# A change to a kernel

A Trainium2 kernel in Tile. Each change is traced through the code before it is run; then its result is given, and at the end why.

## The inputs

From the reference program:

~~~python
D_MODEL = 1024
BATCH = 1
SEQ = 1024
DEPTH = 2
HEAD_DIM = 64
DSW_GROUPS = ((128, 1), (512, 4), (2048, 16))
DSW_HEADS_PER_GROUP = 4
DSW_HEADS = DSW_HEADS_PER_GROUP * len(DSW_GROUPS)
SB_HEADS = D_MODEL // (4 * HEAD_DIM)
W_A = DSW_HEADS * HEAD_DIM
W_B = SB_HEADS * HEAD_DIM
OUT_A = DSW_HEADS_PER_GROUP * HEAD_DIM
OUT_B = W_B
N_IN = 3 * W_A + 3 * W_B + 2 * D_MODEL
BLOCK = 128
D_FF = 2816
CONV_WIDTH = 3
RMS_EPS = 1e-6
kernel_name = "hybrid_dilated_stickbreaking_gated_block"
_drawn_inputs = setup_inputs
def setup_inputs(seed: int = 0) -> dict:
    key = jax.random.key(seed)
    ks = jax.random.split(key, 12)
    f32 = jnp.float32
    x = jax.random.normal(ks[0], (BATCH, SEQ, D_MODEL), f32)
    norm1 = 1.0 + 0.05 * jax.random.normal(ks[1], (DEPTH, D_MODEL), f32)
    w_in = jax.random.normal(ks[2], (DEPTH, D_MODEL, N_IN), f32) * D_MODEL ** -0.5
    b_gate = 0.01 * jax.random.normal(ks[3], (DEPTH, 2 * D_MODEL), f32)
    w_br = jax.random.normal(ks[4], (DEPTH, OUT_A + OUT_B, D_MODEL), f32) * OUT_A ** -0.5
    w_o = jax.random.normal(ks[5], (DEPTH, D_MODEL, D_MODEL), f32) * D_MODEL ** -0.5
    norm2 = 1.0 + 0.05 * jax.random.normal(ks[6], (DEPTH, D_MODEL), f32)
    w_up = jax.random.normal(ks[7], (DEPTH, D_MODEL, 2 * D_FF), f32) * D_MODEL ** -0.5
    conv_w = jax.random.normal(ks[8], (DEPTH, CONV_WIDTH, D_FF), f32) * CONV_WIDTH ** -0.5
    conv_b = 0.01 * jax.random.normal(ks[9], (DEPTH, D_FF), f32)
    w_down = jax.random.normal(ks[10], (DEPTH, D_FF, D_MODEL), f32) * D_FF ** -0.5
    norm_f = 1.0 + 0.05 * jax.random.normal(ks[11], (D_MODEL,), f32)
    return {"x": x, "norm1": norm1, "w_in": w_in, "b_gate": b_gate, "w_br": w_br, "w_o": w_o,
            "norm2": norm2, "w_up": w_up, "conv_w": conv_w, "conv_b": conv_b, "w_down": w_down,
            "norm_f": norm_f}
def setup_inputs(seed=0):
    import zlib
    import numpy as np
    out = dict(_drawn_inputs(seed))
    spreads = {}
    factors = {'b_gate': 25.687, 'conv_b': 7.577}
    for name, (base, spread) in spreads.items():
        noise = np.random.default_rng([zlib.crc32(name.encode()), seed]).standard_normal(out[name].shape)
        drawn = base * np.exp(spread * noise) if base else spread * noise
        out[name] = __import__('jax').numpy.asarray(drawn.astype(out[name].dtype))
    for name, factor in factors.items():
        out[name] = (out[name] * factor).astype(out[name].dtype)
    return out
~~~

## The kernel

This version passes the check below. Parts that the changes do not touch are left out, as marked.

~~~python
import concourse.bass as bass
import concourse.tile as tile
from concourse import mybir
from concourse._compat import with_exitstack
from concourse.masks import make_identity
F32 = mybir.dt.float32
F32R = mybir.dt.float32r
I32 = mybir.dt.int32
BF16 = mybir.dt.bfloat16
AF = mybir.ActivationFunctionType
ALU = mybir.AluOpType
PSUM = bass.MemoryType.PSUM
DRAM = bass.MemoryType.DRAM
P = 128
T = 1024
D = 1024
KD = D // P
HF = 512
DFF = 2816
NF = DFF // P
W_A = 768
OFF_QA, OFF_KA, OFF_VA = 0, W_A, 2 * W_A
OFF_QB, OFF_KB, OFF_VB = 2304, 2560, 2816
OFF_G = 3072
SCALE = 0.125
FAR = 1e30
SLOPES = [2.0 ** (-8.0 * h / 12) for h in range(1, 13)]
EPS = 1e-6
# ... lines 29 to 34 stand in the diff
    return ap.bitcast(F32)
@with_exitstack
def trunk_kernel(ctx, tc, x, norm1, w_in, b_gate, w_br, w_o, norm2, w_up, conv_w, conv_b, w_down, norm_f, out, depth=None, probe=None):
    nc = tc.nc
    act, dve, pe, pool = nc.scalar, nc.vector, nc.tensor, nc.gpsimd
    depth = depth or norm1.shape[0]
    xin, yout = x[0], out[0]
    cp = ctx.enter_context(tc.tile_pool(name="cp", bufs=1))
    sb = ctx.enter_context(tc.tile_pool(name="sb", bufs=1))
    ps = ctx.enter_context(tc.tile_pool(name="ps", bufs=2, space=PSUM))
    dr = ctx.enter_context(tc.tile_pool(name="dr", bufs=1, space=DRAM))
    ident = cp.tile([P, P], F32, name="ident")
    make_identity(nc, ident)
# ... lines 48 to 56 left out
    def masks():
        t = [sb.tile([P, 256], F32, tag="pt", bufs=PT, name=f"msk{i}") for i in range(3)]
        pool.memset(t[0][:, 0:P], 0.0)
        pool.affine_select(t[0][:, 0:P], t[0][:, 0:P], [[-1, P]], ALU.is_gt, -FAR, base=0, channel_multiplier=1)
        dve.tensor_copy(mask_b, t[0][:, 0:P])
        pool.iota(t[1], [[-1, 256]], base=P, channel_multiplier=1, allow_small_or_imprecise_dtypes=True)
        pool.affine_select(t[1], t[1], [[-1, 256]], ALU.is_ge, FAR, base=P, channel_multiplier=1)
        pool.affine_select(t[2], t[1], [[1, 256]], ALU.is_ge, FAR, base=0, channel_multiplier=-1)
        dve.tensor_copy(base0, t[2])
        rem = sb.tile([P, 256], I32, tag="pt", bufs=PT, name="rem")
        pool.iota(rem, [[-1, 256]], base=256, channel_multiplier=1)
        dve.tensor_scalar(rem, rem, 3, None, ALU.bitwise_and)
        dve.tensor_copy(t[0], rem)
        dve.tensor_scalar(t[0], t[0], FAR, None, ALU.mult)
        dve.tensor_tensor(base2, t[1], t[0], ALU.add)
    g1 = cp.tile([P, 1, KD], F32, name="g1")
    g2 = cp.tile([P, 1, KD], F32, name="g2")
    bg = cp.tile([P, 1, 16], F32, name="bg")
    cw = cp.tile([P, 3, NF], F32, name="cw")
# ... lines 76 to 90 stand in the diff
    df = [dr.tile([4, T], F32, name=f"df{i}") for i in range(2)]
    def bank(tag, name):
        return ps.tile([P, 512], F32, tag=tag, name=name)
    def small(name, dtype=F32):
        return sb.tile([P, 512], dtype, tag="pt", bufs=PT, name=name)
    def big(name, dtype=F32):
        return sb.tile([P, 2, T], dtype, tag="e8", bufs=6, name=name)
    def split(hi, lo, src):
        act.copy(hi, src)
        dve.tensor_tensor(lo, src, f32(hi), ALU.subtract)
    def weights(src, cols):
        per = 512 // cols
        got = []
        src = src.rearrange("(k p) n -> p k n", p=P)
        for r in range(0, KD, per):
            raw = sb.tile([P, per, cols], F32, tag="wr", bufs=NRAW, name="w_raw")
            nc.sync.dma_start(raw, src[:, r : r + per, :])
            hi = sb.tile([P, per, cols], F32R, tag="wh", bufs=4, name="w_hi")
            lo = sb.tile([P, per, cols], F32R, tag="wl", bufs=4, name="w_lo")
            split(hi, lo, raw)
            got += [(hi[:, i, :], lo[:, i, :]) for i in range(per)]
        return got
    def product(o, pairs, first=True, last=True):
        n = len(pairs)
        quantum = 2 * 512 // o.shape[-1]
        for i, ((lh, ll), (rh, rl)) in enumerate(pairs):
            pe.matmul(o, lh, rh, start=(first and i == 0), stop=False)
            pe.matmul(o, lh, rl, start=False, stop=False)
            pe.matmul(o, ll, rh, start=False, stop=(last and i == n - 1))
            if i % quantum == quantum - 1 and i < n - 1:
                yield
    def drive(side, main, ratio, lead=0):
        due = 0.0
        for _ in range(lead):
            next(main, 0)
        for _ in side:
            due += ratio
            while due >= 1.0:
                due -= 1.0
                if next(main, 0) == 0:
# ... lines 131 to 153 stand in the diff
                self.now = None
        def advance(self, rate):
            self.due += rate
            while self.due >= 1.0:
                self.due -= 1.0
                if not self.step():
                    self.due = 0.0
        def until(self, names):
            while not set(names) <= self.done:
                assert self.step(), (names, self.done)
        def finish(self):
# ... lines 165 to 170 stand in the diff
                sc, micro = make()
                for f in sc:
                    f()
                    dense.advance(rate)
                dense.done.add(name + "s")
            dense.until(rest)
# ... lines 177 to 187 stand in the diff
                if pending and set(pending[1]) <= dense.done:
# ... lines 189 to 194 stand in the diff
                if nxt and j >= at:
                    nxt.pop(0)()
                    at += gap
                    if not nxt:
                        dense.done.add(items[i + 1][0] + "s")
# ... lines 200 to 206 stand in the diff
            if nxt:
                for f in nxt:
                    f()
                    dense.advance(rate)
                dense.done.add(items[i + 1][0] + "s")
            micro = nmicro
    H = [[None, None], [None, None]]
    def h_part(n, k):
        return H[n][0][:, k, :], H[n][1][:, k, :]
    def new_h(n):
        H[n] = [
            sb.tile([P, KD, HF], F32R, tag=f"hh{n}", name=f"hh{n}"),
            sb.tile([P, KD, HF], F32R, tag=f"hl{n}", name=f"hl{n}"),
        ]
    X = [None, None]
    def new_x(n):
        X[n] = sb.tile([P, KD, HF], F32, tag=f"x{n}", name=f"x{n}")
    ACC = [None, None]
    def norm_add(n, e):
        if e == 0:
            ACC[n] = sb.tile([P, 2, HF], F32, tag="ql", bufs=2, name="nrm")
        acc, sq = ACC[n][:, 0, :], ACC[n][:, 1, :]
        act.activation(sq if e else acc, X[n][:, e, :], AF.Square)
        if e:
            pool.tensor_tensor(acc, acc, sq, ALU.add)
    def norm(n, gain):
        acc = ACC[n][:, 0, :]
        ss = sb.tile([P, 8], F32, tag="ss", bufs=2, name="ss")
        tot = bank("t", "nrm_t")
        for c in range(4):
            pe.matmul(tot[:, c : c + 1], acc[:, c * P : (c + 1) * P], ones, start=True, stop=True, skip_group_check=True)
        yield
        act.activation(ss[:, 0:4], tot[:, 0:4], AF.Sqrt, bias=eps[:, 0:1], scale=1.0 / D)
        dve.reciprocal(ss[:, 4:8], ss[:, 0:4])
        rb = bank("t", "nrm_b")
        for c in range(4):
            pe.matmul(rb[:, c * P : (c + 1) * P], ss[:, 4 + c : 5 + c].to_broadcast([P, P]), ident, start=True, stop=True, skip_group_check=True)
        yield
        new_h(n)
        for e in range(KD):
            hf = small("hf")
            dve.scalar_tensor_tensor(hf, X[n][:, e, :], gain[:, e : e + 1], rb, ALU.mult, ALU.mult)
            hi, lo = H[n][0][:, e, :], H[n][1][:, e, :]
            act.copy(hi, hf)
            (pool if e % 2 else dve).tensor_tensor(lo, hf, f32(hi), ALU.subtract)
            if e < KD - 1:
# ... lines 253 to 260 stand in the diff
                t = 2 * m + j
                n, c = t // 4, t % 4
                tok = slice(c, HF, 4) if tiled else slice(c * P, (c + 1) * P)
                pairs = []
                for k in range(KD):
                    hh, hl = h_part(n, k)
                    pairs.append(((hh[:, tok], hl[:, tok]), w[k]))
                yield from product(o[:, j * 256 : (j + 1) * 256], pairs)
                if j == 0:
                    yield
            ov = o.rearrange("p (j h c) -> p j h c", j=2, h=4)
            vv = vt[:, 2 * m : 2 * m + 2, :, :]
            act.copy(vv[:, :, :, 0:64], ov)
            dve.tensor_tensor(vv[:, :, :, 64:128], ov, f32(vv[:, :, :, 0:64]), ALU.subtract)
            yield
    def view(t, tiled, n):
        if tiled:
            return t.rearrange("p (r n j) -> p n r j", r=4, n=2)[:, n, :, :]
        return t[:, n * HF : (n + 1) * HF]
    def grid(o, tiled):
        return o.rearrange("p (j r) -> p r j", r=4) if tiled else o
    def keys_half(kt, w, n, tiled):
        o = bank("ps", "k_ps")
        yield from product(o, [(w[k], h_part(n, k)) for k in range(KD)])
        og = grid(o, tiled)
        ka, kb = view(kt[:, 0, :], tiled, n), view(kt[:, 1, :], tiled, n)
        act.copy(ka[0:64], og[0:64])
        act.copy(kb[64:128], og[64:128])
        dve.tensor_tensor(ka[64:128], og[0:64], f32(ka[0:64]), ALU.subtract)
        dve.tensor_tensor(kb[0:64], og[64:128], f32(kb[64:128]), ALU.subtract)
        yield
    def queries_half(q, w, n, tiled, scale):
        qt, ql = q
        o = bank("ps", "q_ps")
        yield from product(o, [(w[k], h_part(n, k)) for k in range(KD)])
        og = grid(o, tiled)
        qa, qb, qv = (view(a, tiled, n) for a in (qt[:, 0, :], qt[:, 1, :], ql))
        for q2, src in ((qa, og[0:64]), (qb, og[64:128])):
            act.mul(q2[0:64], src, scale)
            act.mul(q2[64:128], src, scale)
        dve.scalar_tensor_tensor(qv[0:64], og[0:64], scale, f32(qa[0:64]), ALU.mult, ALU.subtract)
# ... lines 302 to 321 stand in the diff
    def scores(o, s, q, k, qs, ks):
        qt, ql = q
        r = slice(64 * s, 64 * s + 64)
        pe.matmul(o, qt[:, s, qs], k[:, s, ks], start=True, stop=False, skip_group_check=True)
        pe.matmul(o, ql[r, qs], k[r, s, ks], start=False, stop=True, skip_group_check=True)
    def parts(src, n, name):
        hi, lo = small(name + "h", F32R), small(name + "l", F32R)
        with tc.high_priority(offset=AHEAD):
            split(hi[:, :n], lo[:, :n], src[:, :n])
        return hi, lo
    def fold(dst, o):
        n = o.shape[-1]
        tmp = small("fold")
        with tc.high_priority(offset=AHEAD):
            act.copy(tmp[0:64, :n], o[64:128, :])
            dve.tensor_tensor(dst, o[0:64, :], tmp[0:64, :n], ALU.add)
    def stick_item(pr, s, qp):
        if "ob" not in R:
            R["ob"] = big("ob")
        q, k, vt, ob = R["qb", pr], R["kb", pr], R["vb"], R["ob"]
        hd = 2 * pr + s
        rows, st, shared = {}, {}, {}
        def score(a):
            i = 2 * qp + a
            L = P * (i + 1)
            bt = rows[a] = sb.tile([P, T], F32, tag="p4", bufs=4, name="beta")
# ... lines 348 to 363 left out
        def turn(kb):
            tp = bank("t", "sb_t")
            todo = blocks(kb)
# ... lines 367 to 389 left out
    def near_item(pr, s):
        if s == 0:
            R["st0", pr] = sb.tile([P, 2, 2, 8], F32, tag="st0", bufs=2, name="st0")
        if "on" not in R:
            R["on"] = big("on")
        q, k, vt, on, st = R["q0", pr], R["k0", pr], R["v0"], R["on"], R["st0", pr]
        slot = 2 * pr + s
        got, shared = {}, {}
        def score(m):
# ... lines 399 to 402 left out
                got[m // 2] = sb.tile([P, T], F32, tag="p4", bufs=4, name="p0")
            z = bank("s", "z0")
            todo = []
# ... lines 406 to 416 left out
        def turn(i, some):
            tp = bank("t", "t0")
# ... lines 419 to 425 left out
        def apply(i, some, n, first, last):
# ... lines 427 to 442 left out
            if last:
                fold(on[64 * s : 64 * s + 64, pr, n * HF : (n + 1) * HF], o)
                if s == 1 and n == 1:
                    tp = bank("t", "st0_t")
                    pe.transpose(tp[0:32, 0:P], st.rearrange("p a s b -> p (a s b)"), ident)
                    row = sb.tile([32, P], F32, tag="pt", bufs=PT, name="st0_r")
                    act.copy(row, tp[0:32, 0:P])
                    nc.sync.dma_start(dn[pr].rearrange("c (b p) -> (c b) p", p=P), row)
        micro = []
# ... lines 452 to 467 left out
    def far_item(pr, s, r, share):
        slot = 2 * pr + s
        qk = [(R["q1", pr], R["k1", pr]), (R["q2", pr], R["k2", pr])]
        if s == 0 and r == 0:
            R["st1", pr] = sb.tile([P, 2, 2, 2, 4], F32, tag="st1", bufs=2, name="st1")
            R["ot", pr] = None
        st = R["st1", pr]
        shared = {}
        def score():
# ... lines 477 to 481 left out
            pt = shared["p"] = sb.tile([P, T], F32, tag="p4", bufs=4, name="p1")
# ... lines 483 to 487 left out
            for n in range(2):
                flat = pt[:, 256:768] if n else pt[:, 0:256]
# ... lines 490 to 496 left out
        def turn(g):
            pt = shared["p"]
            tp = bank("t", "t1")
# ... lines 500 to 503 left out
        def apply(g):
# ... lines 505 to 511 left out
            if r % 2 == 1 and g == 1:
                if R["ot", pr] is None:
                    R["ot", pr] = sb.tile([P, T], F32, tag="ot", name="ot")
# ... lines 515 to 518 left out
    def join(pr):
        st, on, ot = R["st1", pr], R["on"], R["ot", pr]
# ... lines 521 to 529 left out
        dve.tensor_tensor(w[:, 3, :], w[:, 1, :], nat[:, 1, :], ALU.mult)
        dve.tensor_tensor(w[:, 4, :], w[:, 2, :], far_[:, 1, :], ALU.mult)
        dve.tensor_tensor(w[:, 3, :], w[:, 3, :], w[:, 4, :], ALU.add)
        dve.reciprocal(w[:, 5, :], w[:, 3, :])
        dve.tensor_tensor(f[:, 0, :], w[:, 1, :], w[:, 5, :], ALU.mult)
        dve.tensor_tensor(f[:, 1, :], w[:, 2, :], w[:, 5, :], ALU.mult)
        nc.sync.dma_start(tok_view(df[pr]), f.rearrange("j a (s n r) -> j (a s) n r", s=2, n=2))
        fn = sb.tile([P, T], F32, tag="p4", bufs=4, name="fn")
        ft = sb.tile([P, T], F32, tag="p4", bufs=4, name="ft")
        for a, t in enumerate((fn, ft)):
            for s in range(2):
                nc.sync.dma_start(t[64 * s : 64 * s + 64, :], df[pr][2 * a + s, :].partition_broadcast(64))
        dve.tensor_tensor(on[:, pr, :], on[:, pr, :], fn, ALU.mult)
        for n in range(2):
            src = ot.rearrange("p (r n j) -> p n j r", r=4, n=2)[:, n]
            fv = ft.rearrange("p (n j r) -> p n j r", n=2, r=4)[:, n]
            dve.tensor_tensor(fv, src, fv, ALU.mult)
        dve.tensor_tensor(on[:, pr, :], on[:, pr, :], ft, ALU.add)
    def gate(l, c):
# ... lines 549 to 554 stand in the diff
            t = small("gt")
            act.activation(t, o, AF.Identity, bias=bg[:, 0, cc : cc + 1])
            nc.sync.dma_start(gs[e, n, :, ab, :], t)
# ... lines 558 to 605 stand in the diff
            for i in range(8):
                needs = ["b1"] if pr else []
                items.append((f"B{pr}{i}", needs, [], RATE[0], lambda pr=pr, i=i: stick_item(pr, i // 4, i % 4)))
        for pr in range(2):
            for s in range(2):
                items.append((f"N{pr}{s}", [f"0{pr}"], ["v0"], RATE[1], lambda pr=pr, s=s: near_item(pr, s)))
        for pr in range(2):
            share = {}
            for i in range(8):
                if i % 4 == 0:
                    share = {}
                items.append((f"T{pr}{i}", [f"1{pr}", f"2{pr}"], ["v1", "v2"], RATE[2 + pr], lambda pr=pr, i=i, share=share: far_item(pr, i // 4, i % 4, share)))
        attend(dense, items)
        dense.finish()
# ... lines 620 to 628 stand in the diff
            hi, lo = big("oh_" + nm, F32R), big("ol_" + nm, F32R)
            for n in range(2):
                for c in range(2):
                    sl = slice(n * HF, (n + 1) * HF)
                    split(hi[:, c, sl], lo[:, c, sl], src[:, c, sl])
            oh[nm] = (hi, lo)
        todo = [(n, e) for n in range(2) for e in range(KD)]
        gts, wbs, late = {}, [], []
        def gate_in(i):
            if i < len(todo):
                n, e = todo[i]
                gt = gts[i] = sb.tile([P, 2, HF], F32, tag="p4", bufs=4, name="gin")
                nc.sync.dma_start(gt, gs[e, n])
# ... lines 642 to 658 stand in the diff
        for i, (n, e) in enumerate(todo):
            sl = slice(n * HF, (n + 1) * HF)
            if e == 0:
                new_h(n)
            if e % 2 == 0:
                wb = wbs.pop(0)
                branch_in(i + 2)
# ... lines 666 to 672 stand in the diff
                dve.tensor_tensor(gt[:, ab, :], gt[:, ab, :], o, ALU.mult)
            m = small("mrg")
            pool.tensor_tensor(m, gt[:, 0, :], gt[:, 1, :], ALU.add)
            late.append((n, e, m))
# ... lines 677 to 688 stand in the diff
        def conv(j, n, o, halo):
            tap = [cw[:, i, j : j + 1] for i in range(3)]
            c = small("cv")
            act.activation(c, o, AF.Identity, bias=cb[:, 0, j : j + 1], scale=tap[2])
            dve.scalar_tensor_tensor(c[:, 1:], o[:, 0 : HF - 1], tap[1], c[:, 1:], ALU.mult, ALU.add)
            dve.scalar_tensor_tensor(c[:, 2:], o[:, 0 : HF - 2], tap[0], c[:, 2:], ALU.mult, ALU.add)
            if n == 0:
                dve.tensor_copy(halo, o[:, HF - 2 : HF])
            else:
                dve.scalar_tensor_tensor(c[:, 0:1], halo[:, 1:2], tap[1], c[:, 0:1], ALU.mult, ALU.add)
# ... lines 699 to 720 stand in the diff
                lo = sb.tile([P, D], F32R, tag="p4", bufs=4, name="wd_lo")
            else:
                both = big("wd", F32R)
                hi, lo = both[:, 0, :], both[:, 1, :]
            for c in (slice(0, 512), slice(512, 1024)):
                raw = sb.tile([P, 512], F32, tag="wr", bufs=NRAW, name="wd_raw")
                nc.sync.dma_start(raw, w_down[l][j * P : (j + 1) * P, c])
                split(hi[:, c], lo[:, c], raw)
            W[j] = (hi, lo)
        def down(js, n, e, sub=slice(0, HF)):
            ec = slice(e * P, (e + 1) * P)
            sl = slice(n * HF + sub.start, n * HF + sub.stop)
            o = bank("t" if e % 2 else "o", "d_ps")[:, : sub.stop - sub.start]
            for _ in product(o, [((W[j][0][:, ec], W[j][1][:, ec]), (G[j][:, 0, sl], G[j][:, 1, sl])) for j in js]):
                pass
            dve.tensor_tensor(X[n][:, e, sub], X[n][:, e, sub], o, ALU.add)
        sizes = [GRP] * ((NF - 4) // GRP) + [4]
        groups, at = [], 0
# ... lines 739 to 756 stand in the diff
            for e in range(KD):
                down(js, 0, e)
                norm_add(0, e)
            nc.sync.dma_start(xs[0], X[0])
            def second():
                for e in range(KD):
                    down(js, 1, e)
                    norm_add(1, e)
                    yield
            drive(norm(0, g1[:, 0, :]), second(), 0.7, 2)
            nc.sync.dma_start(xs[1], X[1])
            return norm(1, g1[:, 0, :])
        return go
    def leave(down, js):
        gf = sb.tile([P, D], F32, tag="ot", name="gf")
        nc.sync.dma_start(gf, norm_f.partition_broadcast(P))
        def quarter(u):
            for e in range(KD):
                down(js, u // 2, e, slice(256 * (u % 2), 256 * (u % 2) + 256))
                yield
        def store(u):
            for c in range(2):
                n, t0 = u // 2, 256 * (u % 2) + c * P
                ss = sb.tile([P, 8], F32, tag="ss", bufs=2, name="ss")
                y = sb.tile([P, 2, HF], F32, tag="ql", bufs=2, name="y")
                tps = []
                for d2 in range(2):
                    tp = bank("s" if c else "ps", "y_t")
                    for d in range(4):
                        pe.transpose(tp[:, d * P : (d + 1) * P], X[n][:, 4 * d2 + d, t0 : t0 + P], ident)
                    act.activation(y[:, d2, :], tp, AF.Square, accum_out=ss[:, d2 : d2 + 1])
                    tps.append(tp)
                    yield
                dve.tensor_tensor(ss[:, 2:3], ss[:, 0:1], ss[:, 1:2], ALU.add)
                act.activation(ss[:, 3:4], ss[:, 2:3], AF.Sqrt, bias=eps[:, 0:1], scale=1.0 / D)
                dve.reciprocal(ss[:, 4:5], ss[:, 3:4])
                for d2 in range(2):
                    dve.scalar_tensor_tensor(y[:, d2, :], tps[d2], ss[:, 4:5], gf[:, d2 * HF : (d2 + 1) * HF], ALU.mult, ALU.mult)
                nc.sync.dma_start(yout[n * HF + t0 : n * HF + t0 + P, :], y.rearrange("p a b -> p (a b)"))
        for _ in quarter(0):
            pass
        for u in range(1, 4):
            g = quarter(u)
            next(g)
            next(g)
            drive(store(u - 1), g, 1.0)
        for _ in store(3):
            pass
    def first():
# ... lines 806 to 811 stand in the diff
                t0 = n * HF + c * P
                xr = sb.tile([P, T], F32, tag="p4", bufs=4, name="xr")
                nc.sync.dma_start(xr, xin[t0 : t0 + P, :])
                if n == 0 and c == 0:
                    nc.sync.dma_start(gb, norm1[0].partition_broadcast(P))
                sq = sb.tile([P, T], F32, tag="ql", bufs=2, name="xsq")
                ss = sb.tile([P, 8], F32, tag="ss", bufs=2, name="ss")
# ... lines 819 to 826 stand in the diff
                    tv = tp.rearrange("p (e t) -> p e t", e=4)
                    hi, lo = (h[:, e0 : e0 + 4, c * P : (c + 1) * P] for h in H[n])
                    split(hi, lo, tv)
                yield
# ... lines 831 to 842 stand in the diff
        for l in range(depth):
            pending = mixer(l, pending)
            pending = ffn(l, pending, enter(l + 1) if l + 1 < depth else leave)
_INS = ["x", "norm1", "w_in", "b_gate", "w_br", "w_o", "norm2", "w_up", "conv_w", "conv_b", "w_down", "norm_f"]
def kernel(**inputs):
    import numpy as np
    import concourse.bacc as bacc
    from concourse.bass_utils import run_bass_kernel_spmd
    nc = bacc.Bacc("TRN2", target_bir_lowering=False, num_devices=1)
    arrays, args = {}, []
    for name in _INS:
        a = np.ascontiguousarray(inputs[name])
        arrays[f"in_{name}_dram"] = a
        args.append(nc.dram_tensor(f"in_{name}_dram", a.shape, mybir.dt.from_np(a.dtype), kind="ExternalInput").ap())
    args.append(nc.dram_tensor("out_0_dram", (1, T, D), F32, kind="ExternalOutput").ap())
# ... lines 858 to 861 left out
~~~

## The check

Each version is built for the chip and then run in the instruction-level simulator with its race detector on. The run must end, and the outputs must be finite and agree with the reference within bounds. A version can fail by a data race, a semaphore race, a deadlock, NaN or inf, wrong values, a read of memory that it has not written, or a refusal by the build. The simulator fills memory that was never written with NaN and refuses most reads of bytes that still belong to an earlier tile. Tile gives a tile its slot at its first write; tiles of one tag take their slots in the order in which the code first writes them, while other ready work may be reordered; a deadlock over slots is found when the kernel is built.

## Change 1, to the kernel above

~~~diff
--- before.py
+++ after.py
@@ -29,6 +29,7 @@
 GRP = 2
 NRAW = 2
 PT = 5
+WARM = 12
 RATE = (0.7, 0.85, 1.0, 1.2)
 AHEAD = 200
 def f32(ap):
@@ -76,15 +77,12 @@
     cb = cp.tile([P, 1, NF], F32, name="cb")
     def columns(dst, src):
         rows = src.shape[0] * (src.shape[1] // P)
-        flat = src.rearrange("a (c p) -> (a c) p", p=P)
-        d2 = dst.rearrange("p a c -> p (a c)")
-        for r0 in range(0, rows, P):
-            n = min(P, rows - r0)
-            raw = sb.tile([P, P], F32, tag="pt", bufs=PT, name="raw_c")
-            nc.sync.dma_start(raw[:n, :], flat[r0 : r0 + n, :])
-            pt = ps.tile([P, 512], F32, tag="t", name="pt_c")
-            pe.transpose(pt[:, :n], raw[:n, :], ident[:n, :n])
-            dve.tensor_copy(d2[:, r0 : r0 + n], pt[:, :n])
+        raw = sb.tile([P, P], F32, tag="pt", bufs=PT, name="raw_c")
+        nc.sync.dma_start(raw[:rows, :], src.rearrange("a (c p) -> (a c) p", p=P))
+        yield
+        pt = ps.tile([P, 512], F32, tag="t", name="pt_c")
+        pe.transpose(pt[:, :rows], raw[:rows, :], ident[:rows, :rows])
+        dve.tensor_copy(dst.rearrange("p a c -> p (a c)"), pt[:, :rows])
     xs = [dr.tile([P, KD, HF], F32, name=f"xs{n}") for n in range(2)]
     gs = dr.tile([KD, 2, P, 2, HF], F32, name="gs")
     dn = [dr.tile([4, T], F32, name=f"dn{i}") for i in range(2)]
@@ -131,23 +129,35 @@
                     due = -1e9
         for _ in main:
             pass
-    def chain(*gens):
-        for g in gens:
-            yield from g
+    def relay(*units):
+        units = list(units)
+        if units:
+            next(units[0])
+        for i, u in enumerate(units):
+            if i + 1 < len(units):
+                next(units[i + 1])
+            yield from u
     class Dense:
         def __init__(self):
-            self.main, self.fill, self.done, self.now = [], [], set(), None
+            self.main, self.fill, self.done = [], [], set()
+            self.now = self.nxt = None
             self.due = 0.0
+        def choose(self):
+            if self.main and self.main[0][1] <= self.done:
+                name, _, gen = self.main.pop(0)
+            elif self.fill:
+                name, gen = None, self.fill.pop(0)
+            else:
+                return None
+            next(gen)
+            return name, gen
         def step(self):
             while True:
                 if self.now is None:
-                    if self.main and self.main[0][1] <= self.done:
-                        name, _, gen = self.main.pop(0)
-                    elif self.fill:
-                        name, gen = None, self.fill.pop(0)
-                    else:
+                    self.now = self.nxt or self.choose()
+                    if self.now is None:
                         return False
-                    self.now = (name, gen)
+                    self.nxt = self.choose()
                 if next(self.now[1], 0) != 0:
                     return True
                 self.done.add(self.now[0])
@@ -165,6 +175,7 @@
             while self.step():
                 pass
     def attend(dense, items):
+        late = None
         for i, (name, first, rest, rate, make) in enumerate(items):
             if i == 0:
                 dense.until(first)
@@ -177,11 +188,14 @@
             seq = []
             for m, (t, p) in enumerate(micro):
                 seq.append(t)
+                if m == 0 and late:
+                    seq.append(late)
                 if m >= 1:
                     seq.append(micro[m - 1][1])
-            seq.append(micro[-1][1])
-            nxt = []
-            nmicro = None
+            def late(f=micro[-1][1], name=name):
+                f()
+                dense.done.add(name)
+            nxt, nmicro = [], None
             pending = items[i + 1] if i + 1 < len(items) else None
             def begin():
                 nonlocal pending, nxt, nmicro
@@ -189,6 +203,9 @@
                     nxt, nmicro = pending[4]()
                     pending = None
             begin()
+            if pending or i + 1 == len(items):
+                seq.append(late)
+                late = None
             gap = max(1.0, len(seq) * 0.7 / max(1, len(nxt)))
             at = 0.0
             for j, f in enumerate(seq):
@@ -200,7 +217,6 @@
                     dense.advance(rate)
                 f()
                 dense.advance(rate)
-            dense.done.add(name)
             if pending:
                 dense.until(pending[1])
                 begin()
@@ -253,8 +269,9 @@
                 yield
     R = {}
     def values(key, l, off, tag, tiled):
+        w = weights(w_in[l][:, off : off + 256], 256)
+        yield
         vt = R[key] = sb.tile([P, 8, 4, P], F32R, tag=tag, name="v_" + tag)
-        w = weights(w_in[l][:, off : off + 256], 256)
         for m in range(4):
             o = bank("ps", "v_ps")
             for j in range(2):
@@ -302,20 +319,23 @@
         dve.scalar_tensor_tensor(qv[64:128], og[64:128], scale, f32(qb[64:128]), ALU.mult, ALU.subtract)
         yield
     def keys(key, l, off, tiled):
+        w = weights(w_in[l][:, off : off + P], P)
+        yield
         kt = R[key] = big("kt", F32R)
-        w = weights(w_in[l][:, off : off + P], P)
         for n in range(2):
             yield from keys_half(kt, w, n, tiled)
     def queries(key, l, off, tiled, scale):
+        w = weights(w_in[l][:, off : off + P], P)
+        yield
         q = R[key] = (big("qt", F32R), sb.tile([P, T], F32R, tag="ql", bufs=2, name="ql"))
-        w = weights(w_in[l][:, off : off + P], P)
         for n in range(2):
             yield from queries_half(q, w, n, tiled, scale)
     def keys_queries(kk, kq, l, offk, offq, scale):
+        wk = weights(w_in[l][:, offk : offk + P], P)
+        wq = weights(w_in[l][:, offq : offq + P], P)
+        yield
         kt = R[kk] = big("kt", F32R)
         q = R[kq] = (big("qt", F32R), sb.tile([P, T], F32R, tag="ql", bufs=2, name="ql"))
-        wk = weights(w_in[l][:, offk : offk + P], P)
-        wq = weights(w_in[l][:, offq : offq + P], P)
         for n in range(2):
             yield from keys_half(kt, wk, n, False)
             yield from queries_half(q, wq, n, False, scale)
@@ -549,6 +569,7 @@
         ab, e = c % 2, c // 2
         cc = ab * KD + e
         w = weights(w_in[l][:, OFF_G + cc * P : OFF_G + (cc + 1) * P], P)
+        yield
         for n in range(2):
             o = bank("ps", "g_ps")
             yield from product(o, [(w[k], h_part(n, k)) for k in range(KD)])
@@ -558,48 +579,52 @@
             yield
     def wo_chunk(l, n, e):
         w = weights(w_o[l][:, e * P : (e + 1) * P], P)
+        yield
         o = bank("ps", "o_ps")
         yield from product(o, [(w[k], h_part(n, k)) for k in range(KD)])
         dve.tensor_tensor(X[n][:, e, :], X[n][:, e, :], o, ALU.add)
         norm_add(n, e)
         yield
-    def residual_in(n):
-        for c in range(4):
-            xr = sb.tile([P, T], F32, tag="p4", bufs=4, name="xr")
-            t0 = n * HF + c * P
-            nc.sync.dma_start(xr, xin[t0 : t0 + P, :])
-            for e0 in (0, 4):
-                tp = bank("ps" if e0 else "s", "x_t")
-                for e in range(4):
-                    pe.transpose(tp[:, e * P : (e + 1) * P], xr[:, (e0 + e) * P : (e0 + e + 1) * P], ident)
-                dst = X[n][:, e0 : e0 + 4, c * P : (c + 1) * P]
-                if e0:
-                    act.copy(dst, tp.rearrange("p (e t) -> p e t", e=4))
-                else:
-                    dve.tensor_copy(dst, tp.rearrange("p (e t) -> p e t", e=4))
+    def residual_in():
+        for n in range(2):
+            for c in range(4):
+                xr = sb.tile([P, T], F32, tag="ot", name="xr")
+                t0 = n * HF + c * P
+                nc.sync.dma_start(xr, xin[t0 : t0 + P, :])
+                yield
+                for e0 in (0, 4):
+                    tp = bank("ps", "x_t")
+                    for e in range(4):
+                        pe.transpose(tp[:, e * P : (e + 1) * P], xr[:, (e0 + e) * P : (e0 + e + 1) * P], ident)
+                    act.copy(X[n][:, e0 : e0 + 4, c * P : (c + 1) * P], tp.rearrange("p (e t) -> p e t", e=4))
+                yield
     def mixer(l, pending):
         R.clear()
         if l == 0:
-            head = chain(values("vb", l, OFF_VB, "x0", False), keys_queries(("kb", 0), ("qb", 0), l, OFF_KB, OFF_QB, SCALE))
+            head = relay(values("vb", l, OFF_VB, "x0", False), keys_queries(("kb", 0), ("qb", 0), l, OFF_KB, OFF_QB, SCALE))
         else:
-            head = chain(keys_queries(("kb", 0), ("qb", 0), l, OFF_KB, OFF_QB, SCALE), values("vb", l, OFF_VB, "x0", False))
+            head = relay(keys_queries(("kb", 0), ("qb", 0), l, OFF_KB, OFF_QB, SCALE), values("vb", l, OFF_VB, "x0", False))
         drive(pending, head, 2.0 if l == 0 else 0.7, 0 if l == 0 else 2)
-        setup(l)
-        def kq(name, pr, ok, oq, tiled, scale):
-            return chain(keys(("k" + name, pr), l, ok, tiled), queries(("q" + name, pr), l, oq, tiled, scale))
         dense = Dense()
         dense.fill = [gate(l, c) for c in range(16)]
+        def kq(name, pr, after, off, tiled, scale):
+            offk, offq = (OFF_KB, OFF_QB) if name == "b" else (OFF_KA, OFF_QA)
+            return [
+                (None, after, keys(("k" + name, pr), l, offk + off, tiled)),
+                (name + str(pr), after, queries(("q" + name, pr), l, offq + off, tiled, scale)),
+            ]
         dense.main = [
-            ("b1", set(), kq("b", 1, OFF_KB + P, OFF_QB + P, False, SCALE)),
+            (None, set(), setup(l)),
+            *kq("b", 1, set(), P, False, SCALE),
             ("v0", set(), values("v0", l, OFF_VA, "x1", False)),
-            ("00", {"B07s"}, kq("0", 0, OFF_KA, OFF_QA, False, -SCALE)),
-            ("01", {"B17s"}, kq("0", 1, OFF_KA + P, OFF_QA + P, False, -SCALE)),
+            *kq("0", 0, {"B07s"}, 0, False, -SCALE),
+            *kq("0", 1, {"B17s"}, P, False, -SCALE),
             ("v1", {"B17"}, values("v1", l, OFF_VA + 256, "x0", True)),
-            ("10", {"N01s"}, kq("1", 0, OFF_KA + 256, OFF_QA + 256, True, -SCALE)),
-            ("20", {"N11s"}, kq("2", 0, OFF_KA + 512, OFF_QA + 512, True, -SCALE)),
+            *kq("1", 0, {"N01s"}, 256, True, -SCALE),
+            *kq("2", 0, {"N11s"}, 512, True, -SCALE),
             ("v2", {"N11"}, values("v2", l, OFF_VA + 512, "x1", True)),
-            ("11", {"T07s"}, kq("1", 1, OFF_KA + 256 + P, OFF_QA + 256 + P, True, -SCALE)),
-            ("21", {"T07s"}, kq("2", 1, OFF_KA + 512 + P, OFF_QA + 512 + P, True, -SCALE)),
+            *kq("1", 1, {"T07s"}, 256 + P, True, -SCALE),
+            *kq("2", 1, {"T07s"}, 512 + P, True, -SCALE),
         ]
         items = []
         for pr in range(2):
@@ -620,9 +645,7 @@
         on, ob = R["on"], R["ob"]
         for n in range(2):
             new_x(n)
-            if l == 0:
-                residual_in(n)
-            else:
+            if l:
                 nc.sync.dma_start(X[n], xs[n])
         oh = {}
         for nm, src in (("b", ob), ("a", on)):
@@ -642,17 +665,15 @@
                 act.activation(gt, gt, AF.Sigmoid)
         def branch_in(i):
             if i < len(todo):
-                e, wb = todo[i][1], []
+                e, wb = todo[i][1], big("br_w", F32R)
                 for q in range(2):
                     raw = sb.tile([P, 2, 256], F32, tag="wr", bufs=NRAW, name="br_raw")
                     nc.sync.dma_start(raw, w_br[l].rearrange("(k p) n -> p k n", p=P)[:, 2 * q : 2 * q + 2, e * P : (e + 2) * P])
-                    hi = sb.tile([P, 2, 256], F32R, tag="wh", bufs=4, name="br_hi")
-                    lo = sb.tile([P, 2, 256], F32R, tag="wl", bufs=4, name="br_lo")
-                    split(hi, lo, raw)
-                    wb.append((hi, lo))
-                wbs.append(wb)
+                    split(*(wb[:, h, 512 * q : 512 * q + 512].rearrange("p (k n) -> p k n", k=2) for h in range(2)), raw)
+                wbs.append([[wb[:, h, 512 * q : 512 * q + 512].rearrange("p (k n) -> p k n", k=2) for h in range(2)] for q in range(2)])
         def merged(n, e, m):
             split(H[n][0][:, e, :], H[n][1][:, e, :], m)
+        residual = residual_in() if l == 0 else iter(())
         branch_in(0)
         for i in range(3):
             gate_in(i)
@@ -666,7 +687,7 @@
             gt = gts.pop(i)
             ec = slice((e % 2) * P, (e % 2 + 1) * P)
             for ab, nm in enumerate("ab"):
-                o = bank(("s", "t", "o", "ps")[2 * (i % 2) + ab], "br_ps")
+                o = bank("st"[ab], "br_ps")
                 (wh, wl), (xh, xl) = wb[ab], oh[nm]
                 for _ in product(o, [((wh[:, c, ec], wl[:, c, ec]), (xh[:, c, sl], xl[:, c, sl])) for c in range(2)]):
                     pass
@@ -677,12 +698,10 @@
             if len(late) > 1:
                 merged(*late.pop(0))
             gate_in(i + 3)
+            next(residual, None)
         merged(*late.pop(0))
-        for e in range(KD):
-            for _ in wo_chunk(l, 0, e):
-                pass
-        second = chain(*[wo_chunk(l, 1, e) for e in range(KD)])
-        drive(norm(0, g2[:, 0, :]), second, 2.5, 4)
+        both = relay(*[wo_chunk(l, n, e) for n in range(2) for e in range(KD)])
+        drive(norm(0, g2[:, 0, :]), both, 2.5, 36)
         return norm(1, g2[:, 0, :])
     def ffn(l, pending, final):
         G, W = {}, {}
@@ -699,22 +718,35 @@
                 dve.scalar_tensor_tensor(c[:, 0:2], halo, tap[0], c[:, 0:2], ALU.mult, ALU.add)
             act.activation(c, c, AF.Gelu)
             return c
-        def up(j, order=((0, 0), (0, 1), (1, 0), (1, 1))):
-            gt = G[j] = big("gt", F32R)
-            halo = sb.tile([P, 2], F32, tag="halo", bufs=2, name="halo")
-            w, cs = {}, {}
-            for vv, n in order:
-                if vv not in w:
-                    w[vv] = weights(w_up[l][:, vv * DFF + j * P : vv * DFF + (j + 1) * P], P)
-                o = bank("s" if vv else "ps", "u_ps")
-                yield from product(o, [(w[vv][k], h_part(n, k)) for k in range(KD)])
-                if vv == 0:
-                    cs[n] = conv(j, n, o, halo)
-                else:
-                    sl = slice(n * HF, (n + 1) * HF)
-                    dve.tensor_tensor(cs[n], cs[n], o, ALU.mult)
-                    split(gt[:, 0, sl], gt[:, 1, sl], cs[n])
-                yield
+        def begin(j):
+            G[j] = big("gt", F32R)
+            return sb.tile([P, 2], F32, tag="halo", bufs=2, name="halo")
+        def part(j, vv, n, w, cs, halo):
+            o = bank("s" if vv else "ps", "u_ps")
+            yield from product(o, [(w[k], h_part(n, k)) for k in range(KD)])
+            if vv == 0:
+                cs[n] = conv(j, n, o, halo)
+            else:
+                sl = slice(n * HF, (n + 1) * HF)
+                dve.tensor_tensor(cs[n], cs[n], o, ALU.mult)
+                split(G[j][:, 0, sl], G[j][:, 1, sl], cs[n])
+            yield
+        def up_weights(j, vv):
+            return weights(w_up[l][:, vv * DFF + j * P : vv * DFF + (j + 1) * P], P)
+        def up_first():
+            w = [up_weights(0, 0), up_weights(0, 1)]
+            yield
+            halo, cs = begin(0), {}
+            for n in range(2):
+                for vv in range(2):
+                    yield from part(0, vv, n, w[vv], cs, halo)
+        def up(j, vv, cs={}):
+            w = up_weights(j, vv)
+            yield
+            if vv == 0:
+                cs["halo"] = begin(j)
+            for n in range(2):
+                yield from part(j, vv, n, w, cs, cs["halo"])
         def wdown(j, i):
             if i < 2:
                 hi = sb.tile([P, D], F32R, tag="p4", bufs=4, name="wd_hi")
@@ -739,18 +771,24 @@
         for z in sizes:
             groups.append(list(range(at, at + z)))
             at += z
-        drive(pending, up(0, ((0, 0), (1, 0), (0, 1), (1, 1))), 0.7, 2)
+        def down_all(js):
+            for i, j in enumerate(js):
+                wdown(j, i)
+            yield
+            for n in range(2):
+                for e in range(KD):
+                    down(js, n, e)
+                    yield
+        units = [up_first()]
         for gi, js in enumerate(groups):
             for i, j in enumerate(js):
                 if j:
-                    for _ in up(j):
-                        pass
+                    units += [up(j, 0), up(j, 1)]
                 if i == 0 and gi:
-                    for n in range(2):
-                        for e in range(KD):
-                            down(groups[gi - 1], n, e)
-            for i, j in enumerate(js):
-                wdown(j, i)
+                    units.append(down_all(groups[gi - 1]))
+        drive(pending, relay(*units), 0.7, 2)
+        for i, j in enumerate(groups[-1]):
+            wdown(j, i)
         return final(down, groups[-1])
     def enter(l):
         def go(down, js):
@@ -806,6 +844,9 @@
         gb = sb.tile([P, T], F32, tag="ot", name="gb")
         warm = sb.tile([P, 8], F32, tag="ss", bufs=2, name="warm")
         act.activation(warm[:, 0:1], eps, AF.Sqrt)
+        wp = bank("t", "warm")
+        for _ in range(WARM):
+            pe.matmul(wp[:, 0:P], ident, ident, start=True, stop=True)
         for n in range(2):
             new_h(n)
             for c in range(4):
@@ -819,8 +860,9 @@
                 act.activation(sq, xr, AF.Square, accum_out=ss[:, 0:1])
                 act.activation(ss[:, 1:2], ss[:, 0:1], AF.Sqrt, bias=eps[:, 0:1], scale=1.0 / D)
                 dve.reciprocal(ss[:, 2:3], ss[:, 1:2])
-                dve.scalar_tensor_tensor(xr, xr, ss[:, 2:3], gb, ALU.mult, ALU.mult)
                 for e0 in (0, 4):
+                    hd = slice(e0 * P, (e0 + 4) * P)
+                    dve.scalar_tensor_tensor(xr[:, hd], xr[:, hd], ss[:, 2:3], gb[:, hd], ALU.mult, ALU.mult)
                     tp = bank("s", "x_t")
                     for e in range(4):
                         pe.transpose(tp[:, e * P : (e + 1) * P], xr[:, (e0 + e) * P : (e0 + e + 1) * P], ident)
@@ -831,12 +873,16 @@
     def setup(l):
         if l == 0:
             masks()
+        todo = [columns(g2, norm2[l : l + 1]), columns(bg, b_gate[l : l + 1]), columns(cw, conv_w[l]), columns(cb, conv_b[l : l + 1])]
         if l + 1 < depth:
-            columns(g1, norm1[l + 1 : l + 2])
-        columns(g2, norm2[l : l + 1])
-        columns(bg, b_gate[l : l + 1])
-        columns(cw, conv_w[l])
-        columns(cb, conv_b[l : l + 1])
+            todo.append(columns(g1, norm1[l + 1 : l + 2]))
+        for t in todo:
+            next(t)
+        yield
+        for t in todo:
+            for _ in t:
+                pass
+        yield
     with tc.manual_schedule(engines={mybir.EngineType.PE}):
         pending = first()
         next(pending)
~~~

### Trace

1. The hunks in order.
- `WARM = 12`: a constant.
- `columns`: becomes a generator; a `pt` raw tile and DMA, then a yield, then bank `t`, a transpose and a copy.
- `chain` becomes `relay`: each unit's first segment (its weights) is issued one unit early.
- `Dense.choose`/`step`: same prefetch, through `nxt`.
- `attend`: the last micro of an item becomes `late`, possibly carried into the next item.
- `values`, `keys`, `queries`, `keys_queries`, `gate`, `wo_chunk`: weights first (`wr`, `wh`, `wl`), then a yield.
- `residual_in`: a 16-segment generator; `xr` moves to tag `ot`.
- `mixer`: `setup(l)` leaves its place before `Dense()` and becomes `dense.main[0]`.
- `branch_in`: weights go to an `e8` tile; product banks are `s` and `t`.
- The wo chunks: both halves in one relay, lead 36.
- `ffn`: `up` is split by `vv`; `down_all` is added.
- `first`: warm matmuls into bank `t`; the scaling is split into halves.
- `setup`: a generator.

2. `columns` drops its row loop. Do all rows fit 128 partitions? norm2 has 8, b_gate 16, conv_w 3*22 = 66, conv_b 22. Each fits one raw tile, and `pt[:, :rows]` stays inside 512 columns. The shapes close.

3. Layer 0 `setup` holds five raws at once with `PT = 5`. Can another `pt` tile get between them and their transposes? `step` runs `choose()` (masks, five DMAs), then `choose()` again (weights of the next unit, tags `wr`/`wh`/`wl` only), then `next(self.now[1])`, which issues all five transposes. No `pt` write is traced between, so the slots come free. The four `masks` tiles are finished by Pool and DVE operations that need no later raw.

4. `relay` writes up to four `wh`/`wl` tiles for unit i+1 while unit i still holds four, with bufs 4. Unit i's matmuls read only its own tiles, so they finish and free the slots; the later writes wait on them. No cycle.

5. Residual: 2 halves x 4 blocks x 2 segments = 16. `next(residual, None)` runs once for each of 16 `todo` entries. Call 1 issues a DMA, call 2 its transposes, and call 16 the transposes of n=1, c=3. X is complete before any `wo_chunk` adds to it.

6. `drive(norm(0, ...), both, 2.5, 36)`: a `wo_chunk` has product yields at i = 1, 3, 5 plus a last one, so four after the prefetch. Eight chunks for n=0 take 32 steps; 36 covers them before `new_h(0)` replaces H[0] and before ACC[0] is read. Closed.

7. `e8` in the merge: four `oh`/`ol` tiles plus two `br_w` make 6, once `on` and `ob` are split. `up_first`: the n=0 parts give 8 yields. With lead 2 and nine norm yields at 0.7 there are 2 + 6 = 8 calls, so n=1 begins only after norm(1) has built H[1]. The shared default `cs={}` is touched only after the yield, in order j,0 then j,1. In the last group, four `gt` plus two `wd` make 6. These close.

8. `late`: can an item be carried past an `until` that needs its name? `v2` needs `N11`, and T00 does `dense.until(rest)` with v1 and v2. N11 is carried only if unit `20` is already done when N11 starts. `20` waits for `N11s`, set late in N10, and then needs keys plus queries, 8 segments each. The micro count lies in left-out lines, so this closes only as unlikely.

9. Now `setup` as `dense.main[0]`. It holds `masks()`, which writes `mask_b`, `base0` and `base2`; no other printed call of `masks` remains. Before, `setup(l)` was traced before `attend`. When is its first segment traced now? Only inside `choose()`, reached through `step()`.

10. First trips of `attend`. Item 0 is B00 with `first = []`: `while not set(names) <= self.done` is false at once, so no step is taken. Then `sc, micro = make()`; `f()`; `dense.advance(0.7)`. `due` goes 0.0 to 0.7, below 1.0: no step. The second `f()` is traced, `due` = 1.4, and the first `step()` calls `masks()`. So the first score piece is traced before any write of the masks. Pieces of a middle item come long after, and `base0`/`base2` belong to near and far items, also long after.

11. Does that first piece read `mask_b`? `masks` builds it by `affine_select(..., ALU.is_gt, -FAR, ...)`: 0 where p > j, -1e30 elsewhere, an additive mask for a 128x128 diagonal block. It must reach the logits before any nonlinearity. For B00, `score(a)` with qp=0, a=0 has i=0 and L=128: that row is the diagonal block alone. `turn` follows with transposes of the finished rows. The deciding lines of `score` are left out, but an additive -1e30 fits only there.

12. Can Tile's ordering save it? Tile derives dependencies in trace order: a read traced before the write gets no producer, and the later write in `masks` is ordered after that read. Nothing moves the mask ahead. The read meets never-written bytes, which the simulator fills with NaN.

13. Weighing: slots, relay order, H lifetimes and the residual count close; the `late` carry is only possible. The mask read ahead of its writer is fixed by trace order on every schedule, provided the unseen score lines use `mask_b`. The forecast is a read of unwritten memory in layer 0's first stick-breaking score; NaN downstream would be its consequence.

Verdict before the run: it reads memory that it has not written, or goes out of bounds (chance of passing: 14 in 100).

### Result

The version read memory that it had not written, or went out of bounds.

~~~text
RuntimeError: Attempt to read data for sbuf tensor mask_b_77 (id: 10) accessed memory that's uninitialized
~~~

## Trying a fix

Steps 9 to 12 found this fault: `mask_b_77` in the message is the `mask_b` that `masks()` fills inside `setup(0)`. A repair must trace that call before `attend`; calling it ahead of `dense = Dense()` leaves the column loads deferred.

~~~diff
--- before.py
+++ after.py
@@ -606,4 +606,6 @@
             head = relay(keys_queries(("kb", 0), ("qb", 0), l, OFF_KB, OFF_QB, SCALE), values("vb", l, OFF_VB, "x0", False))
         drive(pending, head, 2.0 if l == 0 else 0.7, 0 if l == 0 else 2)
+        if l == 0:
+            masks()
         dense = Dense()
         dense.fill = [gate(l, c) for c in range(16)]
@@ -872,6 +874,4 @@
                 yield
     def setup(l):
-        if l == 0:
-            masks()
         todo = [columns(g2, norm2[l : l + 1]), columns(bg, b_gate[l : l + 1]), columns(cw, conv_w[l]), columns(cb, conv_b[l : l + 1])]
         if l + 1 < depth:
~~~

Every mask write is now traced before the first score piece, so Tile orders the read of `mask_b` after its writer. The four `pt` tiles of `masks` are taken earlier, fit `PT = 5`, and need only Pool and DVE work; the five column tiles keep their step. Since `masks` has no yield, the pace of `Dense` is unchanged. The failing version got past the build, so the risk left is a later fault that the stop hid, in the residual or the carried `late`. Chance of passing: 83 in 100.

The patched version passed the check.

The run confirms that the fault is gone and that no later stop lay behind it in the check; the patched version was not run on a chip. The patch cures it: the writes of `mask_b` again come before its reads in the trace. It gives up only the deferral of `masks()` for layer 0, and the column loads stay queued in `dense.main`. No run tested the other hunks alone. The call need not stand before `attend` itself: any place traced before the first read of each mask would do.

## Why change 1 failed

The deciding rule is Tile's: dependencies are taken from accesses in trace order, so a read traced before its write has no producer to wait for, and the later write is ordered behind it. Before the change, `mixer` ran `setup(l)` to its end, masks included, ahead of `attend(dense, items)`. A chip would not be safe either: the score would use as its mask whatever bytes the slot held (not run).

The trace in hindsight. Steps 9 to 12 decided it. Step 11 rested on left-out score lines; the message settles that `mask_b` is read unwritten. It does not name the reading instruction, so that the first score piece made the read stays inferred from steps 10 and 11.

Step 8 stayed open on the unprinted micro count; the patched version keeps that `late` code and passed, so no fault came of it there.

The counts in steps 5, 6 and 7 (16 segments, 32 steps, 8 calls) recount correctly.

To carry over. When a setup call becomes a generator queued on a scheduler, find the first trip that actually advances it, and check that every tile it writes is written in trace order before that tile's own first reader; here `attend` traces score pieces before the scheduler takes a step.
